# A change to a kernel

A Trainium2 kernel in raw Bass. Each change is traced through the code before it is run; then its result is given, and at the end why.

## The inputs

From the reference program:

~~~python
D_MODEL = 1024
BATCH = 1
SEQ = 512
DEPTH = 2
GRID_W = 64
CTX_LEN = 256
N_MIXERS = 2
N_FNET_LAYERS = (DEPTH + 1) // 2
N_RWKV_LAYERS = DEPTH // 2
N_VRES_LAYERS = N_RWKV_LAYERS - 1
FNET_GROUPS = 4
FNET_GROUP_DIM = D_MODEL // FNET_GROUPS
HEAD_SIZE = 64
N_HEADS = D_MODEL // HEAD_SIZE
D_DECAY_LORA = 64
D_AAA_LORA = 64
D_MV_LORA = 32
D_GATE_LORA = 128
N_DIRS = 2
N_EXPERTS = 16
D_EXPERT = 1024
CAPACITY_FACTOR = 2
NORM_EPS = 1e-6
LNX_EPS = 64e-5
HEAD_DIM = 64
N_GROUP_HEADS = 4
GROUP_WIDTH = N_GROUP_HEADS * HEAD_DIM
MIX_WIDTH = 4 * GROUP_WIDTH
MLA_Q_RANK = 256
MLA_KV_RANK = 128
MLA_NOPE = 64
MLA_ROPE = 32
MLA_V = 64
SWA_KV_HEADS = 2
SWA_WINDOW = 128
IDX_HEADS = 8
IDX_DIM = 32
DSA_TOPK = 256
FOX_HEADS = 4
D_FF = 4 * D_MODEL
ROPE_THETA = 10000.0
Q_BLOCK = 128
EPS = 1e-6
IN_WIDTH = sum(IN_SPLITS)
_drawn_inputs = setup_inputs
def setup_inputs(seed=0):
    out = dict(first_inputs(seed))
    for name, value in second_inputs(seed + 1).items():
        if name != "x":
            out[name + "_2"] = value
    return out
def setup_inputs(seed=0):
    import zlib
    import numpy as np
    out = dict(_drawn_inputs(seed))
    spreads = {}
    factors = {'ada_b': 3.033,
     'fnet_bo': 7.535,
     'rw_w1': 3.38,
     'rw_w2': 3.361,
     'rw_lnx_b': 8.0,
     'mla_q_norm_2': 8.0,
     'mla_kv_norm_2': 5.794,
     'swa_sinks_2': 8.0,
     'fox_b_f_2': 3.88}
    for name, (base, spread) in spreads.items():
        noise = np.random.default_rng([zlib.crc32(name.encode()), seed]).standard_normal(out[name].shape)
        drawn = base * np.exp(spread * noise) if base else spread * noise
        out[name] = __import__('jax').numpy.asarray(drawn.astype(out[name].dtype))
    for name, factor in factors.items():
        out[name] = (out[name] * factor).astype(out[name].dtype)
    return out
~~~

## The kernel

This version passes the check below. Parts that the changes do not touch are left out, as marked.

~~~python
import concourse.bass as bass
from concourse import mybir
from contextlib import ExitStack, contextmanager
import math
import numpy as np
D = 1024
KT = D // 128
NX, NC = 512, 256
NE = 16
CAPX, CAPC = 2 * NX // NE, 2 * NC // NE
FILL = CAPX + CAPC
HALF = 512
RING = 3
ADA_SLABS, FNET_SLABS, EXPERT_SLABS, RWKV_SLABS, LAYER_SLABS = 24, 4, 6, 10, 24
SLABS = ADA_SLABS + FNET_SLABS + 2 * NE * EXPERT_SLABS + RWKV_SLABS + 2 * LAYER_SLABS
WORK = 24 * 1024 + 256
LORA_SLAB = ADA_SLABS + FNET_SLABS + NE * EXPERT_SLABS + 7
CH, GC = 64, 4
NCH, NCX = (NX + NC) // CH, NX // CH
HEADS = 4
TOPK = 128
NEG = -1e30
F_TILES = 18
TM_W = 652
VEC = {}
# ... lines 26 to 30 left out
NVEC = _n
# ... lines 32 to 46 left out
PER = {
    "expert_ctx": dict(slab=12, filled=32, fed=7, asked=4, answered=4),
    "expert": dict(slab=12, filled=24, fed=7, asked=4, answered=4),
    "pair": dict(slab=0, filled=95, fed=27, asked=4, answered=4, afilled=62, masked=36),
    "layer": dict(slab=24, filled=271, fed=14, asked=22, answered=21, afilled=64, weighted=16, normalised=16),
    "ada": dict(slab=3, filled=0, fed=0, asked=0, answered=0),
}
class Tally:
    def __init__(self):
        self.n = 0
        self.loops = []
    def at(self, more=0):
        v = self.n + more
        for i, per in self.loops:
            v = i * per + v
        return v
def place_in(order, name):
    return order.index(name) + 1
class Side:
    def __init__(self, eng, K):
        self.eng, self.K = eng, K
        self.t = {k: Tally() for k in ("slab", "filled", "fed", "asked", "answered", "afilled", "masked", "weighted", "normalised")}
        self.bank, self.abank, self.width = 0, 0, 8
    def add(self, name):
        self.t[name].n += 1
        return 1
    def next(self, name):
        self.t[name].n += 1
        return self.t[name].at()
    def first_bank(self):
        self.bank = 0
        return self.t["filled"].at()
    def reuses(self):
        return self.bank >= self.width
    def reused(self):
        return self.t["filled"].at(1 - self.width)
    def next_bank(self):
        self.bank += 1
        return self.K.banks[(self.bank - 1) % self.width]
    def split_banks(self):
        self.bank, self.abank, self.width = 0, 0, 4
    def next_act_bank(self):
        self.abank += 1
        return self.K.banks[4 + (self.abank - 1) % 4]
    def act_reuses(self):
        return self.abank >= 4
    def act_reused(self):
        return self.t["afilled"].at(-3)
    def mask_value(self, i, no):
        return i * PER["pair"]["masked"] + no
    def group(self, order, name):
        i, per = self.pair
        return i * per[order] + (self.K.first[order] + place_in(self.K.orders[order], name))
    def slot(self):
        return self.t["slab"].n % RING
    def landed(self):
        turn = self.t["slab"]
        v = 16 * (turn.n // RING + 1)
        for i, per in turn.loops:
            v = i * (16 * per // RING) + v
        return v
    def next_slab(self):
        self.t["slab"].n += 1
        return self.K.ring[(self.t["slab"].n - 1) % RING]
    @contextmanager
    def loop(self, name, turns):
        first = {k: t.n for k, t in self.t.items()}
        with self.eng.Fori(0, turns) as i:
            for k, t in self.t.items():
                t.loops.append((i, PER[name].get(k, 0)))
            yield i
            for k, t in self.t.items():
                t.loops.pop()
                got = t.n - first[k]
                if got and got != PER[name].get(k, 0):
                    self.K.wrong.add((name, k, got))
                if got:
                    t.n = first[k] + PER[name].get(k, 0) * turns
def build(nc, slabs_d, vecs_d, tabs1_d, tabs2_d, aux_d, x_d, ctx_d, out_d, spill_d):
    f32 = mybir.dt.float32
    ALU = mybir.AluOpType
    ACT = mybir.ActivationFunctionType
    AX = mybir.AxisListType.X
    stack = ExitStack()
    with stack:
        def sb(name, shape):
            return stack.enter_context(nc.sbuf_tensor(name, shape, f32))
        def sem(name):
            return stack.enter_context(nc.semaphore(name))
# ... lines 136 to 142 left out
        work = sb("work", [128, WORK])
        ksum_t = sb("ksum_t", [128, NX])
        P = [stack.enter_context(nc.psum_tensor(f"bank{i}", [128, 512], f32)) for i in range(8)]
        slab_loaded = [sem(f"slab_loaded{s}") for s in range(RING)]
        filled_act, drained_act, masked, spilled, pe_steps, weighted, normalised = (sem(n) for n in ("filled_act", "drained_act", "masked", "spilled", "pe_steps", "weighted", "normalised"))
        slab_used, filled, drained, fed, mix_used = (sem(n) for n in ("slab_used", "filled", "drained", "fed", "mix_used"))
        asked, answered, tables_loaded, aux_loaded, stored = (sem(n) for n in ("asked", "answered", "tables_loaded", "aux_loaded", "stored"))
# ... lines 150 to 153 left out
        def vec(name):
            return vecs[:, VEC[name][0]:VEC[name][1]]
        def tab(name):
            return tabs1[:, TAB1[name][0]:TAB1[name][1]]
        def cut(whole, at, *shape):
            n = math.prod(shape)
            v = whole[:, at:at + n]
            if len(shape) == 2:
                v = v.rearrange("p (a b) -> p a b", a=shape[0])
            if len(shape) == 3:
                v = v.rearrange("p (a b c) -> p a b c", a=shape[0], b=shape[1])
            return v
        def flat(t):
            return t[:, :, :].rearrange("p a b -> p (a b)")
# ... lines 168 to 180 left out
        AB = cut(work, 0, 6, 4 * 512)
# ... lines 182 to 216 left out
        NT, MT, QB, QK, BK, AM = ([] for _ in range(6))
# ... lines 218 to 238 left out
        XX = [z.rearrange("p (x c n) -> p x c n", x=2, c=NCH) for z in (rxf[:, 0:1536], scaled[0])]
        X, XT = ([z[:, j, :, :] for z in XX] for j in range(2))
        T = MT
        NL = [rxf[:, 1536 + j * 768:1536 + (j + 1) * 768].rearrange("p (c n) -> p c n", c=NCH) for j in range(2)]
        WU = [z.rearrange("p (c n) -> p c n", c=NCH) for z in (rxf[:, 1536:3072], scaled[1])]
# ... lines 244 to 247 left out
        Z = [Zs[:, d * CH:(d + 1) * CH] for d in range(2)]
# ... lines 249 to 258 left out
        def tab2(name):
            return tabs2[:, TAB2[name][0]:TAB2[name][1]]
# ... lines 261 to 265 left out
        VA, o = cut(work, o, 4, 256), o + 4 * 256
        S, o = cut(work, o, HEADS, NX), o + HEADS * NX
        PT, o = cut(work, o, HEADS, NX), o + HEADS * NX
        assert o <= WORK, o
        up = cut(work, o2, 32, NX)
        sq2 = cut(work, o2, KT, NX)
        ring_in = flat(ring[(SLABS - 2 * LAYER_SLABS + 5) % RING])
        SS, PTs = ([z, cut(ring_in, j * HEADS * NX, HEADS, NX)] for j, z in enumerate((S, PT)))
        score, rest, keep = Fm[:, 0, :], Fm[:, 1, :], Fm[:, 2, :]
        cumk = rcf.rearrange("p (h n) -> p h n", h=HEADS)
        aux = hcf[:, 0:1280]
        pv = hcf[:, 1280:1307]
# ... lines 278 to 281 left out
        lfb = hcf[:, 1408:1920].rearrange("p (j n) -> p j n", j=4)
        rstd2 = PT[:, 0, :]
        OT = hx
        def heads(v):
            out = []
            for h in range(HEADS):
                r, r32 = 64 * (h % 2), 32 * h
                rows, rows32 = slice(r, r + 64), slice(r32, r32 + 32)
                if v == "mla":
                    out.append(([(QN, h // 2, KN, h // 2, rows), (QR, None, Fm, 16, rows32)],
                                (VA, 128 * (h // 2)), h // 2, rows))
                elif v == "swa":
                    out.append(([(Fm, 3 + h // 2, Fm, 5, rows)], (VT, 0), 2 + h // 2, rows))
                elif v == "dsa":
                    out.append(([(Fm, 6 + h // 2, Fm, 8 + h // 2, rows)], (VT, 128 + 128 * (h // 2)), 4 + h // 2, rows))
                else:
                    out.append(([(Fm, 12 + h // 2, Fm, 14 + h // 2, rows)], (VT, 384 + 128 * (h // 2)), 6 + h // 2, rows))
            return out
        SCALE = {"mla": 96 ** -0.5, "swa": 64 ** -0.5, "dsa": 64 ** -0.5, "fox": 64 ** -0.5}
        VARIANTS = ("mla", "swa", "dsa", "fox")
        ROPED = [(Fm, 3, 64), (Fm, 4, 64), (Fm, 5, 64), (Fm, 6, 64), (Fm, 7, 64), (Fm, 8, 64), (Fm, 9, 64),
                 (QR, None, 32), (Fm, 10, 32), (Fm, 11, 32), (Fm, 16, 32), (Fm, 17, 32)]
        def tile(t, j):
            return t if j is None else t[:, j, :]
        def span(v, i):
            return (128 * max(0, i - 1) if v == "swa" else 0), 128 * (i + 1)
        ATTENTION = [(v, i) for v in VARIANTS for i in range(4)]
        CHAIN = [tuple(range(NCH)), (3, 2, 1, 0) + tuple(range(NCH - 1, 3, -1))]
        BATCHES = [slice(GC * b, GC * b + GC) for b in range(3)]
        def gathers(ctx):
            return (range(0, 4), range(4, KT)) if ctx else (range(0, KT),)
        UNITS = [(d_, bi_, b_) for d_ in range(2) for bi_, b_ in enumerate(BATCHES)]
        PAIR_DVE = [("sum", 0), ("sum", 1)] + [("vt", b_) for b_ in range(3)]
# ... lines 315 to 318 left out
        PAIR_ACT = [("pre", d_, j_) for d_ in range(2) for j_ in range(4)]
# ... lines 320 to 323 left out
        def mask_no(d, l, b):
            return 6 * l + 3 * d + b + 1
        W_MIX = [(1, "w", 1, 1), (4, "a", 1, 1), (5, "g", 1, 1), (0, "r", 4, 2), (2, "k", 4, 2), (3, "v", 4, 2)]
# ... lines 327 to 344 left out
        def _(pe):
            me = Side(pe, K)
            t = me.t
            def mm(out, lhsT, rhs, k, n):
                return pe.matmul(out, lhsT, rhs, start=(k == 0), stop=(k == n - 1))
            def square_sums(parts):
                pe.wait_ge(fed, me.next("fed"))
                pe.wait_ge(drained, me.first_bank())
                for sq, n, w in parts:
                    if me.reuses():
                        pe.wait_ge(drained, me.reused())
                    b = me.next_bank()
                    for k in range(n):
                        m = mm(b[:, 0:w], ones, sq[:, k, 0:w], k, n)
                    m.then_inc(filled, me.add("filled"))
            def transposed(parts):
                if me.reuses():
                    pe.wait_ge(drained, me.reused())
                b = me.next_bank()
                for in_, rows, at in parts:
                    m = pe.transpose(b[0:in_.shape[1], at:at + rows], in_, ident[0:rows, 0:rows])
                m.then_inc(filled, me.add("filled"))
            def dense(src, segs, then=None):
                pe.wait_ge(slab_loaded[me.slot()], me.landed())
                w = me.next_slab()
                for j in range(4):
                    for h, n in segs:
                        if me.reuses():
                            pe.wait_ge(drained, me.reused())
                        b = me.next_bank()
                        for k in range(KT):
                            m = mm(b[:, 0:n], w[:, k, j * 128:(j + 1) * 128], h[:, k, :], k, KT)
                        m.then_inc(filled, me.add("filled"))
                pe.drain().then_inc(slab_used, 1)
# ... lines 379 to 409 left out
            for f in range(KT):
                g, half = f // 2, f % 2
                for seg, tiles in ((0, range(0, 4)), (1, range(4, 6))):
# ... lines 413 to 416 left out
                    for part in range(2):
                        for j, tt in enumerate(tiles):
# ... lines 419 to 421 left out
                            else:
                                rhs, wdt = wf[:, 1024 + (part * 2 + j) * 256:1024 + (part * 2 + j + 1) * 256], NC
                            m = mm(b[:, 0:wdt], AB[:, tt, at:at + 128], rhs, n, 2 * len(tiles))
                            n += 1
                    m.then_inc(filled, me.add("filled"))
# ... lines 427 to 431 left out
            def moe(l, ctx):
                tiles = 6 if ctx else 4
                S_ = CAPX + CAPC if ctx else CAPX
                W = NX + NC * ctx
# ... lines 436 to 438 left out
                def htile(k, tt):
                    return hx[:, k, tt * 128:(tt + 1) * 128] if tt < 4 else hc[:, k, (tt - 4) * 128:(tt - 3) * 128]
# ... lines 441 to 463 left out
                def bank():
                    pe.wait_ge(drained, me.reused())
                    return me.next_bank()
                def slab():
                    pe.wait_ge(slab_loaded[me.slot()], me.landed())
                    return me.next_slab()
# ... lines 470 to 553 left out
            me.next_slab()
            K.first = {"dve": t["filled"].n, "act": t["afilled"].n}
            K.orders = {"dve": PAIR_DVE, "act": PAIR_ACT}
            two = (slice(0, 64), slice(64, 128))
            def heads2(out, lhsT, rhs, k=0, n=1):
                for r in two:
                    m = pe.matmul(out[r], lhsT[r], rhs[r], start=(k == 0), stop=(k == n - 1))
                return m
            def turn2(out, in_):
                lower, upper = two
                pe.transpose(out[lower], in_[lower], eye2[lower])
                return pe.matmul(out[upper], in_[upper], eye2[upper], start=True, stop=True)
            with me.loop("pair", KT) as i:
                me.pair = (i, {"dve": PER["pair"]["filled"], "act": PER["pair"]["afilled"]})
                pe.wait_ge(fed, me.next("fed"))
                pe.wait_ge(drained, me.first_bank())
# ... lines 570 to 581 left out
                for d in range(2):
                    rows = two[d]
                    for lhsT, rhs in ((w2p, HW), (a2p, HA)):
                        for a, n in ((0, NC), (NC, NX)):
                            if me.act_reuses():
                                pe.wait_ge(drained_act, me.act_reused())
                            mm(me.next_act_bank()[:, 0:n], lhsT[rows, :], rhs[rows, a:a + n], 0, 1).then_inc(filled_act, me.add("afilled"))
                for d in range(2):
                    pe.wait_ge(fed, me.next("fed"))
                    for bi, b in enumerate(BATCHES):
# ... lines 592 to 604 left out
                        for c in range(GC):
                            at = CH * (b.start + c)
                            for q, src in enumerate((bd[d], kd[d])):
                                m = turn2(p[:, c * 128 + q * CH:c * 128 + (q + 1) * CH], src[:, at:at + CH])
                        m.then_inc(filled_act, me.add("afilled"))
                        pe.wait_ge(drained_act, me.act_reused())
                        p = me.next_act_bank()
                        pe.sem_inc(pe_steps)
                        for c in range(GC):
                            m = turn2(p[:, c * CH:(c + 1) * CH], ar[d][:, b.start + c, 0:CH])
                        m.then_inc(filled_act, me.add("afilled"))
                for d, bi, b in UNITS:
                    pe.wait_ge(drained, me.group("dve", ("MT", d, bi)))
# ... lines 618 to 620 left out
                    for c in range(GC):
                        m = heads2(p[:, c * CH:(c + 1) * CH], MT[d][:, b.start + c, :], Vt[:, b.start + c, :])
                    m.then_inc(filled_act, me.add("afilled"))
                for d, bi, b in UNITS:
                    pe.wait_ge(masked, me.mask_value(i, mask_no(d, 0, bi)))
# ... lines 626 to 631 left out
                for l in range(1, 6):
                    for d, bi, b in UNITS:
# ... lines 634 to 638 left out
                        for c in range(GC):
                            m = heads2(p[:, c * CH:(c + 1) * CH], NL[d][:, b.start + c, :], X[d][:, b.start + c, :])
                        m.then_inc(filled_act, me.add("afilled"))
                    for d, bi, b in UNITS:
                        pe.wait_ge(drained_act, me.group("act", ("T", d, l, bi)))
# ... lines 644 to 651 left out
                for d, bi, b in UNITS:
# ... lines 653 to 657 left out
                    for c in range(GC):
                        m = heads2(p[:, c * 128:(c + 1) * 128], XT[d][:, b.start + c, :], AM[d][:, b.start + c, :])
                    m.then_inc(filled_act, me.add("afilled"))
                for d, bi, b in UNITS:
                    pe.wait_ge(drained_act, me.group("act", ("WU", d, bi)))
# ... lines 663 to 718 left out
            with me.loop("layer", 2):
# ... lines 720 to 747 left out
                for tiles in ((0, 1), (2,)):
# ... lines 749 to 751 left out
                    for k, j in enumerate(tiles):
                        m = mm(b[:, :], ones, S[:, j, :], k, len(tiles))
                    m.then_inc(filled, me.add("filled"))
                pe.wait_ge(fed, me.next("fed"))
# ... lines 756 to 776 left out
                for tl, j, d in ROPED:
# ... lines 778 to 780 left out
                    mm(b[:, :], tab2(f"rot{d}"), tile(tl, j), 0, 1).then_inc(filled, me.add("filled"))
                for h in range(HEADS):
                    pe.wait_ge(fed, me.next("fed"))
                    if me.reuses():
                        pe.wait_ge(drained, me.reused())
                    b = me.next_bank()
                    for j in range(4):
                        at = 384 - 128 * j
                        m = mm(b[:, :], lfb[:, j, :], tab2("upto")[:, at:at + NX], j, 4)
                    m.then_inc(filled, me.add("filled"))
                pe.wait_ge(fed, me.next("fed"))
                pe.wait_ge(drained, me.first_bank())
                me.split_banks()
                def scores(v, i):
                    k0, k1 = span(v, i)
                    q = slice(128 * i, 128 * i + 128)
                    if v == "dsa" and i > 0:
                        for h in range(8):
                            rows = slice(32 * (h % 4), 32 * (h % 4) + 32)
                            pe.wait_ge(drained, me.reused())
                            mm(me.next_bank()[:, 0:k1], Fm[rows, 10 + h // 4, q], Fm[rows, 17, 0:k1], 0, 1).then_inc(filled, me.add("filled"))
                    for parts, _, _, _ in heads(v):
                        for qt, qj, kt_, kj, rows in parts:
                            if me.reuses():
                                pe.wait_ge(drained, me.reused())
                            b = me.next_bank()
                            mm(b[:, 0:k1 - k0], tile(qt, qj)[rows, q], tile(kt_, kj)[rows, k0:k1], 0, 1).then_inc(filled, me.add("filled"))
                scores(*ATTENTION[0])
                for u, (v, i) in enumerate(ATTENTION):
                    if u + 1 < len(ATTENTION):
                        scores(*ATTENTION[u + 1])
                    k0, k1 = span(v, i)
                    pe.wait_ge(normalised, me.next("normalised"))
                    for h in range(HEADS):
                        if me.act_reuses():
                            pe.wait_ge(drained_act, me.act_reused())
                        b = me.next_act_bank()
                        for a in range(0, k1 - k0, 128):
                            m = pe.transpose(b[:, a:a + 128], SS[u % 2][:, h, a:a + 128], ident)
                        m.then_inc(filled_act, me.add("afilled"))
                    for h, (_, (vt, vc), _, _) in enumerate(heads(v)):
                        pe.wait_ge(drained_act, me.t["afilled"].at(h + 1 - HEADS))
                        pe.wait_ge(drained, me.reused())
                        b = me.next_bank()
                        nk = (k1 - k0) // 128
                        for kk in range(nk):
                            m = mm(b[:, 0:128], vt[:, k0 // 128 + kk, vc:vc + 128], PTs[u % 2][:, h, kk * 128:(kk + 1) * 128], kk, nk)
                        m.then_inc(filled, me.add("filled"))
                me.width = 8
                pe.wait_ge(fed, me.next("fed"))
                pe.wait_ge(drained, me.first_bank())
                for _ in range(2):
                    dense(None, [(OT, NX)])
                square_sums([(sq2, KT, NX)])
                pe.wait_ge(fed, me.next("fed"))
                pe.wait_ge(drained, me.first_bank())
                for _ in range(8):
                    dense(None, [(hx, NX)])
                pe.wait_ge(fed, me.next("fed"))
                pe.wait_ge(drained, me.first_bank())
                for half in range(2):
                    banks = [me.next_bank() for _ in range(4)]
                    for kg in range(4):
                        pe.wait_ge(slab_loaded[me.slot()], me.landed())
                        w = me.next_slab()
# ... lines 846 to 853 left out
        def _(act):
            me = Side(act, K)
            t = me.t
            def root(x):
                act.wait_ge(asked, me.next("asked"))
                act.activation(x, x, ACT.Sqrt)
                act.drain().then_inc(answered, me.add("answered"))
# ... lines 861 to 864 left out
            def moe(l, ctx):
                tiles = 6 if ctx else 4
                S_ = CAPX + CAPC if ctx else CAPX
# ... lines 868 to 872 left out
                with me.loop("expert_ctx" if ctx else "expert", NE // 2):
                    me.bank += 2 * len(gathers(ctx)) + (4 if ctx else 2)
                    for _ in range(4):
                        b, _ = me.next_bank(), me.next_bank()
# ... lines 877 to 883 left out
            for what, dst in (("w", HW), ("g", HG)):
# ... lines 885 to 890 left out
                act.drain().then_inc(answered, me.add("answered"))
            with me.loop("pair", KT):
                me.split_banks()
                root(ksq)
                for d in range(2):
                    for q, dst in ((0, lw[d]), (1, bd[d])):
                        for a, n in ((0, NC), (NC, NX)):
                            act.wait_ge(filled_act, me.next("afilled"))
                            act.activation(dst[:, a:a + n], me.next_act_bank()[:, 0:n], ACT.Sigmoid, bias=pp[:, 2 * q + d:2 * q + d + 1])
                            act.drain().then_inc(drained_act, 1)
# ... lines 901 to 908 left out
                for d, bi, b in UNITS:
                    act.wait_ge(filled_act, me.next("afilled"))
                    act.activation(BK[d][:, b, :], me.next_act_bank()[:, :].rearrange("p (c n) -> p c n", c=GC), ACT.Copy)
                    act.drain().then_inc(drained_act, 1)
                    act.wait_ge(filled_act, me.next("afilled"))
                    act.activation(AM[d][:, b, 0:CH], me.next_act_bank()[:, 0:256].rearrange("p (c n) -> p c n", c=GC), ACT.Copy)
                    act.drain().then_inc(drained_act, 1)
                for d, bi, b in UNITS:
                    act.wait_ge(filled_act, me.next("afilled"))
                    act.activation(AM[d][:, b, CH:128], me.next_act_bank()[:, 0:256].rearrange("p (c n) -> p c n", c=GC), ACT.Copy)
                    act.drain().then_inc(drained_act, 1)
                for l in range(1, 6):
                    for d, bi, b in UNITS:
                        act.wait_ge(filled_act, me.next("afilled"))
                        act.activation(T[d][:, b, :], me.next_act_bank()[:, 0:256].rearrange("p (c n) -> p c n", c=GC), ACT.Copy)
                        act.drain().then_inc(drained_act, 1)
                for d, bi, b in UNITS:
                    act.wait_ge(filled_act, me.next("afilled"))
                    act.activation(WU[d][:, b, :], me.next_act_bank()[:, :].rearrange("p (c n) -> p c n", c=GC), ACT.Copy)
                    act.drain().then_inc(drained_act, 1)
# ... lines 929 to 934 left out
            act.wait_ge(asked, me.next("asked"))
            act.dma_start(tabs2, tabs2_d).then_inc(tables_loaded, 16)
            with me.loop("layer", 2) as l:
                act.wait_ge(asked, me.next("asked"))
                act.dma_start(aux, aux_d[l]).then_inc(aux_loaded, 16)
                root(rstd2)
                root(S[:, 0:2, :])
                act.wait_ge(asked, me.next("asked"))
                act.activation(le, le, ACT.Exp)
                act.drain().then_inc(answered, me.add("answered"))
                act.wait_ge(asked, me.next("asked"))
                act.activation(le, le, ACT.Ln)
                act.drain().then_inc(answered, me.add("answered"))
                me.split_banks()
                def exponentials(u):
                    v, i = ATTENTION[u]
                    n = span(v, i)[1] - span(v, i)[0]
                    act.wait_ge(asked, me.next("asked"))
                    for h in range(HEADS):
                        act.activation(SS[u % 2][:, h, 0:n], SS[u % 2][:, h, 0:n], ACT.Exp, bias=mxn[u % 2][:, h:h + 1], accum_out=sums[u % 2][:, h:h + 1])
                    if v == "swa":
                        act.activation(esink[u % 2], esink[u % 2], ACT.Exp)
                    act.drain().then_inc(answered, me.add("answered"))
                exponentials(0)
                for u, (v, i) in enumerate(ATTENTION):
                    if u + 1 < len(ATTENTION):
                        exponentials(u + 1)
                    n = span(v, i)[1] - span(v, i)[0]
                    for h in range(HEADS):
                        act.wait_ge(filled_act, me.next("afilled"))
                        act.activation(PTs[u % 2][:, h, 0:n], me.next_act_bank()[:, 0:n], ACT.Copy)
                        act.drain().then_inc(drained_act, 1)
                me.width = 8
                root(rstd2)
            root(rstd2)
            act.wait_ge(asked, me.next("asked"))
            act.dma_start(out_d.rearrange("(k p) t -> p k t", p=128), hx[:, :, :]).then_inc(stored, 16)
            act.wait_ge(stored, 16)
        @block.vector
        def _(v):
            me = Side(v, K)
            t = me.t
            def pass_on():
                v.memset(cell, 0.0)
            def tt(out, a, b, op):
                v.tensor_tensor(out, a, b, op)
            def ts(out, a, s1, op0, s2=None, op1=None):
                if op1 is None:
                    v.tensor_scalar(out, a, s1, None, op0)
                else:
                    v.tensor_scalar(out, a, s1, s2, op0, op1)
            def stt(out, a, s, b, op0, op1):
                v.scalar_tensor_tensor(out, a, s, b, op0, op1)
            def bc(x, *shape):
                return x.to_broadcast(list(shape))
            def inverse_roots(parts, root, eps):
                at = 0
                for w, n in parts:
                    v.wait_ge(filled, me.next("filled"))
                    b = me.next_bank()
                    ts(root[:, at:at + w], b[:, 0:w], 1.0 / n, ALU.mult, eps, ALU.add)
                    v.drain().then_inc(drained, 1)
                    at += w
                v.drain().then_inc(asked, me.add("asked"))
                v.wait_ge(answered, me.next("answered"))
                v.reciprocal(root[:, 0:at], root[:, 0:at])
                v.drain()
# ... lines 1002 to 1019 left out
            def modulated(l, which):
                return lambda k, j: (mod[:, l, 3 * which + 1, k, j:j + 1], mod[:, l, 3 * which, k, j:j + 1])
# ... lines 1022 to 1061 left out
            def moe(l, ctx):
                tiles = 6 if ctx else 4
                S_ = CAPX + CAPC if ctx else CAPX
                W = NX + NC * ctx
# ... lines 1066 to 1074 left out
                v.drain()
                tt(af, lg, bc(am.unsqueeze(2), 128, tiles, NE), ALU.subtract)
                v.drain().then_inc(drained, 1)
                v.drain().then_inc(asked, me.add("asked"))
# ... lines 1079 to 1126 left out
                def picks(first):
                    for j in range(2):
                        tt(pickx[j][:, :, :], bc(tab("iota_row")[:, 0:CAPX].unsqueeze(1), 128, 4, CAPX),
                           bc(stok[:, 0:4, bass.ds(first + j, 1)], 128, 4, CAPX), ALU.is_equal)
                        if ctx:
                            tt(pickc[j][:, :, :], bc(tab("iota_row")[:, CAPX:CAPX + CAPC].unsqueeze(1), 128, 2, CAPC),
                               bc(stok[:, 4:6, bass.ds(first + j, 1)], 128, 2, CAPC), ALU.is_equal)
                            v.tensor_copy(eselc[0:NE, j * CAPC:(j + 1) * CAPC], bc(ident[0:NE, bass.ds(first + j, 1)], NE, CAPC))
                        v.tensor_copy(eselx[0:NE, j * CAPX:(j + 1) * CAPX], bc(ident[0:NE, bass.ds(first + j, 1)], NE, CAPX))
                        v.tensor_copy(affe[:, j, 0:tiles].unsqueeze(2), aff_wide[:, 0:tiles, bass.ds(first + j, 1)])
                    v.drain().then_inc(fed, me.add("fed"))
# ... lines 1138 to 1142 left out
                with me.loop("expert_ctx" if ctx else "expert", NE // 2) as e:
                    for j in range(2):
                        for fs in gathers(ctx):
                            v.wait_ge(filled, me.next("filled"))
                            b = me.next_bank()
                            v.tensor_copy(xsT[j][:, fs[0]:fs[-1] + 1, 0:S_], b[:, 0:len(fs) * S_].rearrange("p (a b) -> p a b", a=len(fs)))
                            v.drain().then_inc(drained, 1)
                        v.drain().then_inc(fed, me.add("fed"))
# ... lines 1151 to 1204 left out
            def shifted(k):
                g = hxg[:, k, :, :]
                src, dst, edge = [
# ... lines 1208 to 1210 left out
                    ((slice(1, 8), slice(None)), (slice(0, 7), slice(None)), (slice(7, 8), slice(None)))][k // 2]
                tt(dxg[:, dst[0], dst[1]], g[:, src[0], src[1]], g[:, dst[0], dst[1]], ALU.subtract)
                ts(dxg[:, edge[0], edge[1]], g[:, edge[0], edge[1]], -1.0, ALU.mult)
                c = hc[:, k, :]
                s, d, e = ((slice(0, NC - 1), slice(1, NC), slice(0, 1)) if k < KT // 2 else
                           (slice(1, NC), slice(0, NC - 1), slice(NC - 1, NC)))
                tt(dc[:, d], c[:, s], c[:, d], ALU.subtract)
                ts(dc[:, e], c[:, e], -1.0, ALU.mult)
            stream = 0
# ... lines 1220 to 1269 left out
            v.wait_ge(spilled, 16)
            with me.loop("pair", KT) as p:
                me.pair = (p, {"dve": PER["pair"]["filled"], "act": PER["pair"]["afilled"]})
                v.tensor_copy(pp[:, 0:9], rwp[:, bass.ds(p, 1), :].rearrange("p a b -> p (a b)"))
                for q, dst in enumerate((w2p, a2p, g2p)):
# ... lines 1275 to 1301 left out
                for d in range(2):
# ... lines 1303 to 1312 left out
                    if d == 1:
                        tt(L3, bc(ET3, 128, NCH, CH), L3, ALU.subtract)
                        v.drain()
                        tt(Lc[d], Lc[d], lw[d], ALU.add)
                        v.drain()
                    tt(E1[d], Lc[d], lw[d], ALU.subtract)
                    v.drain().then_inc(asked, me.add("asked"))
                    tt(kd[d][:, 0:NC], kd[d][:, 0:NC], kc, ALU.mult)
# ... lines 1321 to 1336 left out
                for d, bi, b in UNITS:
                    xb = slice(b.start - GC, b.stop - GC)
                    for dst, mask, q in ((NT[d], None, QB[d]), (MT[d], tab("strict")[:, d * CH:(d + 1) * CH], QK[d])):
                        v.wait_ge(filled, me.next("filled"))
                        p3 = me.next_bank()[:, :].rearrange(chunked, c=GC)
                        if mask is None:
                            v.tensor_copy(dst[:, b, :], p3[:, :, 0:CH])
                        else:
                            tt(dst[:, b, :], p3[:, :, 0:CH], bc(mask.unsqueeze(1), 128, GC, CH), ALU.mult)
                        if bi:
                            tt(q[:, xb, :], p3[:, :, CH:128], bc(tab("incl")[:, d * CH:(d + 1) * CH].unsqueeze(1), 128, GC, CH), ALU.mult)
# ... lines 1348 to 1427 left out
                v.drain()
                tt(Y, Y, ksum, ALU.add)
                v.drain()
                tt(rx, Y, tb, ALU.mult)
                v.drain()
            me.width = 8
            v.drain().then_inc(asked, me.add("asked"))
            v.wait_ge(spilled, 32)
            v.drain().then_inc(slab_used, 3)
            v.drain().then_inc(fed, me.add("fed"))
            me.first_bank()
            for f in range(KT):
                v.wait_ge(filled, me.next("filled"))
                b = me.next_bank()
                stt(resx[:, f, :], b[:, :], mod[:, 1, 2, f, 0:1], resx[:, f, :], ALU.mult, ALU.add)
                v.drain().then_inc(drained, 1)
            v.drain()
            moe(1, False)
            v.drain()
            norm([segx], [sqx], rstd, lambda k, j: (vec("final_g")[:, k:k + 1], None))
            v.drain()
            v.tensor_copy(resx[:, :, :], hx[:, :, :])
            v.drain().then_inc(asked, me.add("asked"))
            v.wait_ge(tables_loaded, 80)
            with me.loop("layer", 2) as l:
                v.tensor_copy(pv, layer2[:, bass.ds(l, 1), :].rearrange("p a b -> p (a b)"))
                v.drain().then_inc(asked, me.add("asked"))
                segs = [(resx, hx, NX, 0)]
                norm(segs, [sq2], rstd2, lambda k, j: (pv[:, k:k + 1], None))
                v.drain().then_inc(fed, me.add("fed"))
                me.first_bank()
                for f in range(F_TILES):
                    v.wait_ge(filled, me.next("filled"))
                    b = me.next_bank()
                    v.tensor_copy(Fm[:, f, :], b[:, :])
                    v.drain().then_inc(drained, 1)
                for c0, n in ((0, 256), (256, TM_W - 256)):
                    for i in range(4):
                        v.wait_ge(filled, me.next("filled"))
                        b = me.next_bank()
                        v.tensor_copy(VT[:, i, c0:c0 + n], b[:, 0:n])
                        v.drain().then_inc(drained, 1)
                v.drain()
                tt(S[:, 0:3, :], Fm[:, 0:3, :], Fm[:, 0:3, :], ALU.mult)
                v.drain().then_inc(fed, me.add("fed"))
                me.first_bank()
                inverse_roots([(NX, 256), (NX, 128)], S[:, 0:2, :].rearrange("p a b -> p (a b)"), 1e-6)
                for k in range(3):
                    stt(Fm[:, k, :], Fm[:, k, :], pv[:, 16 + k:17 + k], S[:, k // 2, :], ALU.mult, ALU.mult)
# ... lines 1477 to 1483 left out
                v.wait_ge(answered, me.next("answered"))
                stt(lf, lf, 0.0, le, ALU.min, ALU.subtract)
                v.wait_ge(aux_loaded, l * 16 + 16)
                pass_on()
# ... lines 1488 to 1500 left out
                for dst, j, d in ROPED:
# ... lines 1502 to 1504 left out
                    tt(S[:, 0, :], b[:, :], tab2(f"sin{d}"), ALU.mult)
                    v.drain().then_inc(drained, 1)
                    tt(x, x, tab2(f"cos{d}"), ALU.mult)
                    v.drain()
                    tt(x, x, S[:, 0, :], ALU.add)
                    v.drain()
                for h in range(HEADS):
                    v.tensor_copy(lfb, bc(lf[:, :, h:h + 1], 128, 4, 128))
                    v.drain().then_inc(fed, me.add("fed"))
                    v.wait_ge(filled, me.next("filled"))
                    b = me.next_bank()
                    v.tensor_copy(cumk[:, h, :], b[:, :])
                    v.drain().then_inc(drained, 1)
                v.drain().then_inc(fed, me.add("fed"))
                me.split_banks()
                def weights(u):
                    v.wait_ge(answered, me.next("answered"))
                    if ATTENTION[u][0] == "swa":
                        tt(sums[u % 2], sums[u % 2], esink[u % 2], ALU.add)
                        v.drain()
                    v.reciprocal(sums[u % 2], sums[u % 2])
                    v.drain().then_inc(weighted, 1)
                def logits(u):
                    va, i = ATTENTION[u]
                    S, PT = SS[u % 2], PTs[u % 2]
                    k0, k1 = span(va, i)
                    n = k1 - k0
                    causal = tab2("causal")[:, 384 - 128 * i + k0:384 - 128 * i + k1]
                    mask = causal
                    if va == "swa":
                        mask = tab2("window")[:, 384 - 128 * i + k0:384 - 128 * i + k1]
                    before = u - 1
                    if va == "dsa" and i > 0:
                        sc, rs = score[:, 0:n], rest[:, 0:n]
                        for h in range(8):
                            v.wait_ge(filled, me.next("filled"))
                            b = me.next_bank()
                            wcol = VT[:, i, 640 + h:641 + h]
                            ts(rs if h else sc, b[:, 0:n], 0.0, ALU.max, wcol, ALU.mult)
                            v.drain().then_inc(drained, 1)
                            if before >= 0:
                                weights(before)
                                before = -1
                            if h:
                                tt(sc, sc, rs, ALU.add)
                                v.drain()
                        tt(rs, sc, causal, ALU.add)
                        for _ in range(TOPK // 8):
                            v.drain()
                            v.max(t8, rs)
                            v.drain()
                            v.match_replace(rs, t8, rs, -3e38)
                        v.drain()
                        ts(keep[:, 0:n], rs, -2e38, ALU.is_gt, NEG, ALU.mult)
                        v.drain()
                        mask = keep[:, 0:n]
                    for h, (parts, _, _, _) in enumerate(heads(va)):
                        if va == "fox":
                            tt(PT[:, h, 0:n], causal, cumk[:, h, 0:n], ALU.subtract)
                            v.drain()
                            mask = PT[:, h, 0:n]
                        v.wait_ge(filled, me.next("filled"))
                        b = me.next_bank()
                        stt(S[:, h, 0:n], b[:, 0:n], SCALE[va], mask, ALU.mult, ALU.add)
                        v.drain().then_inc(drained, 1)
                        if before >= 0:
                            weights(before)
                            before = -1
                        if len(parts) == 2:
                            v.wait_ge(filled, me.next("filled"))
                            b = me.next_bank()
                            stt(S[:, h, 0:n], b[:, 0:n], SCALE[va], S[:, h, 0:n], ALU.mult, ALU.add)
                            v.drain().then_inc(drained, 1)
                    v.tensor_reduce(mx[u % 2], S[:, :, 0:n], AX, ALU.max)
                    v.drain()
                    if va == "swa":
                        tt(mx[u % 2], mx[u % 2], pv[:, 19:23], ALU.max)
                        v.drain()
                        tt(esink[u % 2], pv[:, 19:23], mx[u % 2], ALU.subtract)
                    ts(mxn[u % 2], mx[u % 2], -1.0, ALU.mult)
                    v.drain().then_inc(asked, me.add("asked"))
                logits(0)
                for u, (va, i) in enumerate(ATTENTION):
                    if u + 1 < len(ATTENTION):
                        logits(u + 1)
                    else:
                        weights(u)
                    for _, _, ot, rows in heads(va):
                        v.wait_ge(filled, me.next("filled"))
                        b = me.next_bank()
                        v.tensor_copy(OT[rows, ot, 128 * i:128 * i + 128], b[rows, 0:128])
                        v.drain().then_inc(drained, 1)
                me.width = 8
                v.drain().then_inc(slab_used, 1)
                v.drain().then_inc(fed, me.add("fed"))
                me.first_bank()
                for f in range(KT):
                    v.wait_ge(filled, me.next("filled"))
                    b = me.next_bank()
                    tt(resx[:, f, :], resx[:, f, :], b[:, :], ALU.add)
                    v.drain().then_inc(drained, 1)
                v.drain()
                norm(segs, [sq2], rstd2, lambda k, j: (pv[:, 8 + k:9 + k], None))
                v.drain().then_inc(fed, me.add("fed"))
                me.first_bank()
                for f in range(32):
                    v.wait_ge(filled, me.next("filled"))
                    b = me.next_bank()
                    ts(up[:, f, :], b[:, :], 0.0, ALU.max)
                    v.drain().then_inc(drained, 1)
                    tt(up[:, f, :], up[:, f, :], up[:, f, :], ALU.mult)
                v.drain().then_inc(fed, me.add("fed"))
                me.first_bank()
                for f in range(KT):
                    v.wait_ge(filled, me.next("filled"))
                    b = me.next_bank()
                    tt(resx[:, f, :], resx[:, f, :], b[:, :], ALU.add)
                    v.drain().then_inc(drained, 1)
# ... lines 1623 to 1626 left out
        def _(pool):
            me = Side(pool, K)
            with me.loop("pair", KT) as i:
                me.pair = (i, {"dve": PER["pair"]["filled"], "act": PER["pair"]["afilled"]})
                for l in range(6):
                    m = [levels[:, d, l, :].unsqueeze(1).to_broadcast([128, GC, CH]) for d in range(2)]
# ... lines 1633 to 1644 left out
            with me.loop("layer", 2):
                for u, (va, i) in enumerate(ATTENTION):
                    n = span(va, i)[1] - span(va, i)[0]
                    pool.wait_ge(weighted, me.next("weighted"))
                    pool.tensor_tensor(SS[u % 2][:, :, 0:n], SS[u % 2][:, :, 0:n], sums[u % 2].unsqueeze(2).to_broadcast([128, HEADS, n]), ALU.mult)
                    pool.drain().then_inc(normalised, 1)
        if K.wrong:
            raise ValueError(f"counts of the loops: {sorted(K.wrong)}")
def shape_tables():
# ... lines 1654 to 1688 left out
    q = p[:, None]
    t2["causal"] = np.where(x <= q, 0.0, NEG)
    t2["window"] = np.where((x <= q) & (q - x < 128), 0.0, NEG)
    t2["upto"] = (x >= q) * 1.0
# ... lines 1693 to 1697 left out
    def seq(T):
        m = np.arange(T)
        a = 2 * np.pi * (np.outer(m, m) % T) / T
        r = 1.0 / math.sqrt(T * 256)
        both = np.stack([np.cos(a) * r, -np.sin(a) * r])
        return both.reshape(2, T // 128, 128, T).transpose(2, 0, 1, 3).reshape(128, -1)
# ... lines 1704 to 1707 left out
def lay_out(i):
# ... lines 1709 to 1713 left out
    def add(w):
        nonlocal n
        k, cols = w.shape
        for c in range(0, cols, 512):
            part = w[:, c:c + 512]
            slabs[n].reshape(128, 8, 512)[:, 0:k // 128, 0:part.shape[1]] = part.reshape(k // 128, 128, -1).transpose(1, 0, 2)
            n += 1
    def moe(l):
        for e in range(0, NE, 2):
            for j in range(2):
                for h in range(2):
                    add(g["moe_wg"][l, e + j][:, 512 * h:512 * h + 512])
                    add(g["moe_wu"][l, e + j][:, 512 * h:512 * h + 512])
            for h in range(2):
                for j in range(2):
                    add(g["moe_wd"][l, e + j][:, 512 * h:512 * h + 512])
# ... lines 1730 to 1749 left out
    order = np.concatenate([acq, ackv, bq[swap], bk, cq, ck, cqi, dq, dk, np.tile(akr, 4), np.tile(cki, 4), bv, cv, dv, cw, df])
# ... lines 1751 to 1765 left out
    def tiles(v):
        return v.reshape(-1, 128).T
    def rows(v):
        return np.broadcast_to(v.reshape(1, -1), (128, v.size))
# ... lines 1770 to 1784 left out
def kernel(**inputs):
# ... lines 1786 to 1791 left out
    args = [nc.dram_tensor(name, a.shape, _mybir.dt.from_np(a.dtype), kind="ExternalInput").ap() for name, a in arrays.items()]
    out = nc.dram_tensor("outT", (D, NX), _mybir.dt.float32, kind="ExternalOutput").ap()
    spill = nc.dram_tensor("spill", (128, KT * NX), _mybir.dt.float32, kind="Internal").ap()
# ... lines 1795 to 1798 left out
~~~

## The check

Each version is built for the chip and then run in the instruction-level simulator with its race detector on. The run must end, and the outputs must be finite and agree with the reference within bounds. A version can fail by a data race, a semaphore race, a deadlock, NaN or inf, wrong values, a read of memory that it has not written, or a refusal by the build. The simulator fills memory that was never written with NaN and refuses most reads of bytes that still belong to an earlier tile. The race detector takes semaphore waits and drains, with what follows from them, as order. Queue order serves between TensorE's matmuls and transposes, except in the row-tile case below; on another engine it does not order a compute instruction's write after an earlier compute instruction's read, whatever the distance. It also counts as data races, when nothing orders them, two engines on one PSUM bank and 32-partition quadrant, reads included; two matmuls from different row tiles of one tiling mode into one bank and quadrant; and two Pool instructions in which different Q7 cores both read or both write the same 16 partitions, the cores being counted from each operand's start partition. A wait on an engine's compute instruction covers its earlier compute instructions. Most reads of SBUF or PSUM bytes last written under another tensor's name are refused, padding included.

## Change 1, to the kernel above

~~~diff
--- before.py
+++ after.py
@@ -806,9 +806,8 @@
                             b = me.next_bank()
                             mm(b[:, 0:k1 - k0], tile(qt, qj)[rows, q], tile(kt_, kj)[rows, k0:k1], 0, 1).then_inc(filled, me.add("filled"))
                 scores(*ATTENTION[0])
+                scores(*ATTENTION[1])
                 for u, (v, i) in enumerate(ATTENTION):
-                    if u + 1 < len(ATTENTION):
-                        scores(*ATTENTION[u + 1])
                     k0, k1 = span(v, i)
                     pe.wait_ge(normalised, me.next("normalised"))
                     for h in range(HEADS):
@@ -818,6 +817,8 @@
                         for a in range(0, k1 - k0, 128):
                             m = pe.transpose(b[:, a:a + 128], SS[u % 2][:, h, a:a + 128], ident)
                         m.then_inc(filled_act, me.add("afilled"))
+                    if u + 2 < len(ATTENTION):
+                        scores(*ATTENTION[u + 2])
                     for h, (_, (vt, vc), _, _) in enumerate(heads(v)):
                         pe.wait_ge(drained_act, me.t["afilled"].at(h + 1 - HEADS))
                         pe.wait_ge(drained, me.reused())
@@ -956,14 +957,15 @@
                         act.activation(esink[u % 2], esink[u % 2], ACT.Exp)
                     act.drain().then_inc(answered, me.add("answered"))
                 exponentials(0)
+                exponentials(1)
                 for u, (v, i) in enumerate(ATTENTION):
-                    if u + 1 < len(ATTENTION):
-                        exponentials(u + 1)
                     n = span(v, i)[1] - span(v, i)[0]
                     for h in range(HEADS):
                         act.wait_ge(filled_act, me.next("afilled"))
                         act.activation(PTs[u % 2][:, h, 0:n], me.next_act_bank()[:, 0:n], ACT.Copy)
                         act.drain().then_inc(drained_act, 1)
+                    if u + 2 < len(ATTENTION):
+                        exponentials(u + 2)
                 me.width = 8
                 root(rstd2)
             root(rstd2)
@@ -1526,14 +1528,13 @@
                     v.drain().then_inc(weighted, 1)
                 def logits(u):
                     va, i = ATTENTION[u]
-                    S, PT = SS[u % 2], PTs[u % 2]
+                    S = SS[u % 2]
                     k0, k1 = span(va, i)
                     n = k1 - k0
                     causal = tab2("causal")[:, 384 - 128 * i + k0:384 - 128 * i + k1]
                     mask = causal
                     if va == "swa":
                         mask = tab2("window")[:, 384 - 128 * i + k0:384 - 128 * i + k1]
-                    before = u - 1
                     if va == "dsa" and i > 0:
                         sc, rs = score[:, 0:n], rest[:, 0:n]
                         for h in range(8):
@@ -1542,9 +1543,6 @@
                             wcol = VT[:, i, 640 + h:641 + h]
                             ts(rs if h else sc, b[:, 0:n], 0.0, ALU.max, wcol, ALU.mult)
                             v.drain().then_inc(drained, 1)
-                            if before >= 0:
-                                weights(before)
-                                before = -1
                             if h:
                                 tt(sc, sc, rs, ALU.add)
                                 v.drain()
@@ -1559,17 +1557,16 @@
                         v.drain()
                         mask = keep[:, 0:n]
                     for h, (parts, _, _, _) in enumerate(heads(va)):
+                        if u >= 2:
+                            v.wait_ge(filled_act, me.next("afilled"))
                         if va == "fox":
-                            tt(PT[:, h, 0:n], causal, cumk[:, h, 0:n], ALU.subtract)
+                            tt(S[:, h, 0:n], causal, cumk[:, h, 0:n], ALU.subtract)
                             v.drain()
-                            mask = PT[:, h, 0:n]
+                            mask = S[:, h, 0:n]
                         v.wait_ge(filled, me.next("filled"))
                         b = me.next_bank()
                         stt(S[:, h, 0:n], b[:, 0:n], SCALE[va], mask, ALU.mult, ALU.add)
                         v.drain().then_inc(drained, 1)
-                        if before >= 0:
-                            weights(before)
-                            before = -1
                         if len(parts) == 2:
                             v.wait_ge(filled, me.next("filled"))
                             b = me.next_bank()
@@ -1584,17 +1581,20 @@
                     ts(mxn[u % 2], mx[u % 2], -1.0, ALU.mult)
                     v.drain().then_inc(asked, me.add("asked"))
                 logits(0)
+                logits(1)
+                weights(0)
                 for u, (va, i) in enumerate(ATTENTION):
                     if u + 1 < len(ATTENTION):
-                        logits(u + 1)
-                    else:
-                        weights(u)
+                        weights(u + 1)
+                    if u + 2 < len(ATTENTION):
+                        logits(u + 2)
                     for _, _, ot, rows in heads(va):
                         v.wait_ge(filled, me.next("filled"))
                         b = me.next_bank()
                         v.tensor_copy(OT[rows, ot, 128 * i:128 * i + 128], b[rows, 0:128])
                         v.drain().then_inc(drained, 1)
                 me.width = 8
+                me.t["afilled"].n += 2 * HEADS
                 v.drain().then_inc(slab_used, 1)
                 v.drain().then_inc(fed, me.add("fed"))
                 me.first_bank()
~~~

### Trace

1. The hunks, in the diff's order.
 - PE: `scores(*ATTENTION[1])` moves ahead of the loop. Inside it, `scores(u + 2)` follows the transposes of u and precedes the PV matmuls of u. This touches banks 0-3, `filled` and `drained`.
 - ACT: `exponentials(1)` is hoisted, and `exponentials(u + 2)` follows the PT copies of u. This touches SS, sums, esink, `asked` and `answered`.
 - DVE `logits`: the `before`/`weights` calls go. A wait `filled_act >= me.next("afilled")` per head appears for u >= 2. The fox mask scratch moves from PT to S.
 - DVE loop: `logits(0)`, `logits(1)`, `weights(0)`, then per trip `weights(u + 1)`, `logits(u + 2)` and the PV copies. At the end `afilled.n += 2 * HEADS`.

2. Does the fill order on banks 0-3 still match? PE fills scores0, scores1, scores2, PV0, scores3, PV1, ..., scores15, PV13, PV14, PV15. DVE drains logits0, logits1, logits2, PV0, logits3, PV1, ..., PV15. Each fill meets its own drain, and totals per layer are unchanged, so `filled` stays at 271. `me.reused()` is a count three fills back and follows the same sequence. Closed.

3. Is there a cycle? Trip u=0: DVE has done `weights(0)` ahead of its loop, after the answer to exp 0, and Pool normalises 0. PE transposes 0 and ACT copies PT 0. DVE `weights(1)` needs exp 1, which ACT did before its loop. `logits(2)` needs the transposes of 0 and scores2, both ahead of PV0 on PE. ACT exp 2 needs `asked` from logits 2, after the PT copies of 0. Trip u=1: `weights(2)` needs exp 2, which is available. PV0 needs `drained_act` for copies 0. Middle trip u=7: `weights(8)` needs exp 8, which follows the copies of 6 and `asked` of logits 8. Last trips: u=14 does `weights(15)`, and u=15 does only the PV copies. No cycle appears.

4. Other buffers of parity u % 2.
 - `sums[0]`: exp 2 writes it after the PT copies of 0, which wait on the transposes of 0, which wait on Pool's `normalised`. Pool's read is therefore finished.
 - `mxn[0]`: logits 2 rewrites it after `weights(0)` waited on exp 0's answer.
 - `esink`: `weights(u)` reads it and drains before `logits(u + 2)` writes it.
 - `PTs[0]`: the copies of 2 wait on the transposes of 2, issued after PV0 on PE. A wait on an engine's compute instruction covers its earlier compute instructions.
 - PV's wait `me.t["afilled"].at(h + 1 - HEADS)` sees no `afilled` added by `scores`, so its value is unchanged.

5. What orders the DVE write of `SS[u % 2]` in logits(u+2) after Pool's normalisation and PE's transposes of u? For mla, swa and dsa, the first write of S is `stt(S[:, h, 0:n], b[:, 0:n], ...)`, after `v.wait_ge(filled, me.next("filled"))` on a score of u+2. PE issues that score after the transposes of u, and covering earlier PE work gives the order whatever the new `filled_act` wait does. For fox, head 0 writes `tt(S[:, h, 0:n], causal, cumk[:, h, 0:n], ALU.subtract)` before the `filled` wait of its unit. There only the new `filled_act` wait protects. Heads 1 to 3 come after head 0's `filled` wait and are covered.

6. What value does that wait carry? `Side.__init__` makes a fresh `self.t` per engine, so DVE has its own `afilled` tally. Semaphore `filled_act` counts PE's fills from the start of the kernel. Printed PE additions in the pair loop: 8 "pre", 12 for BK and AM, 6, 30 and 6, in all 62, matching `PER["pair"]["afilled"]`. Over KT = 8 trips that is 496 before the layer loop.

7. Does DVE's tally reach 496? `loop` ends with `if got: t.n = first[k] + PER[name].get(k, 0) * turns`, so an engine that adds nothing in a loop keeps its old count. All 62 pair fills are consumed on ACT by `act.wait_ge(filled_act, me.next("afilled"))`, and those consuming lines are printed. The printed DVE pair lines call only `me.next("filled")`. DVE sets `me.pair`, and `me.group` yields positions from `K.first` without touching any tally. No printed DVE line before this change adds `afilled`, and the diff seeds none. DVE lines 1275-1301, 1303-1312, 1321-1336 and 1348-1427 are left out, so a hidden addition cannot be excluded. On the printed lines the base is 0.

8. The count check inside the layer loop: DVE adds 14 * 4 = 56 by waits and 8 at the end, 64, equal to `PER["layer"]["afilled"]`. `K.wrong` stays empty and the build raises nothing. The check compares only the increase within the loop, so a missing base of 496 goes unnoticed.

9. Values by hand, l = 0. Unit 2, head 0 waits for `filled_act >= 1`, and unit 12, head 0 for 10 * 4 + 1 = 41. The semaphore already holds at least 496 then. The right value for the first head of unit 10's transposes would be 496 + 41 = 537. In l = 1 DVE's value is 64 higher, 105, still below 496. Every one of these waits passes at once.

10. Does anything else order unit 12's head-0 write after unit 10's readers? DVE order: trip 9 does `weights(10)`, logits 11 and the PV copies of 9; trip 10 does `weights(11)` and then logits 12. The PV9 `filled` wait covers PE only through PV9, and the transposes of 10 come after it. `weights(11)` waits on exp 11, which follows the PT copies of 9 on ACT, so it reaches only the transposes of 9. Pool's multiply of `SS[0]` for unit 10 starts from `weighted`, and DVE never waits on `normalised`. Thus `tt(S[:, 0, 0:128], ...)` can run beside Pool's in-place multiply and PE's `pe.transpose(..., SS[u % 2][:, h, a:a + 128], ident)` on the same bytes, unordered. A late read would also take mask values for probabilities.

11. Remaining places. The fox `stt` reads `mask = S[:, h, 0:n]` and writes the same range, element for element, after a drain. Its operands are one PSUM tensor and one SBUF tensor, which is legal. No new name is introduced. Units 2 to 11 remain safe by step 5.

12. Weighing: the first fault is at unit 12, head 0 of the first layer. On the printed lines no schedule has an edge there, so a race detector working from waits and drains should report it ahead of any output comparison. What remains open is whether an omitted DVE line brings its `afilled` to 496. If one does, the wait is exact and the rest closes, which would mean a pass. The forecast is a data race on SS between the fox mask write and Pool's multiply or PE's transposes.

Verdict before the run: it fails with a data race (chance of passing: 22 in 100).

### Result

The version failed with a data race.

~~~text
RaceCondition: Single-core race (core 0)
WRITE(work) without proper synchronization with prior op READ(work) which is PE instruction #19728, but this WRITE is only synchronized with PE instructions through #19727.
Prior Instruction I-6021 :  PE Matmult wait:S[drained_act]>=R[PE_tmp_5985] out=[dt.float32@bank4_set:[[512, 128], [1, 128]]] in=[dt.float32@tabs1_sb_set:[[2338, 128], [1, 128]], dt.float32@work_set+20400:[[24832, 128], [1, 128]]] start_tensor_calc=True stop_tensor_calc=True is_transpose=True tile_size=(128, 128) tile_position=(0, 0) 
Current Instruction I-12141 : DVE TensorTensor wait:S[filled_act]>=R[DVE_tmp_12138] out=[dt.float32@work_set+20400:[[24832, 128], [1, 128]]] in=[dt.float32@work_set+2688:[[24832, 128], [1, 128]], dt.float32@resc_set:[[2048, 128], [1, 128]]] op=AluOpType.subtract 
~~~

## Trying a fix

Steps 6 to 10 found this. The DVE TensorTensor at `work` 20400, reading head 0 of `cumk` in `resc`, is unit 12's fox mask. PE #19728 is unit 10's first transpose; PV9 ends at #19727. DVE's `afilled` lacks the layer base that PE's tally has.

~~~diff
--- before.py
+++ after.py
@@ -806,4 +806,5 @@
                             b = me.next_bank()
                             mm(b[:, 0:k1 - k0], tile(qt, qj)[rows, q], tile(kt_, kj)[rows, k0:k1], 0, 1).then_inc(filled, me.add("filled"))
+                K.first["layer"] = me.t["afilled"].n
                 scores(*ATTENTION[0])
                 scores(*ATTENTION[1])
@@ -1452,4 +1453,5 @@
             v.drain().then_inc(asked, me.add("asked"))
             v.wait_ge(tables_loaded, 80)
+            me.t["afilled"].n = K.first["layer"]
             with me.loop("layer", 2) as l:
                 v.tensor_copy(pv, layer2[:, bass.ds(l, 1), :].rearrange("p a b -> p (a b)"))
~~~

DVE now starts from PE's own count, so unit 12 head 0 waits for unit 10's head-0 transposes, which already waited on Pool. Those transposes need only `weights(10)` and earlier copies, all ahead of that wait, so no cycle appears. The seed precedes the loop, so its increase stays 64. The risks are that the blocks are not traced in printed order, which the use of `K.first` makes unlikely, and a hidden second race. Chance of passing: 88 in 100.

The patched version passed the check.

The race is gone, so the run supports taking PE's count as the base; it was not run on a chip. The patch cures the fault: head 0's write now follows the transposes. "need only `weights(10)` and earlier copies" is too narrow: PE first passes `scores(11)` and PV9, which wait on `drained`, though for drains ahead of that wait too. No part of the change is given up, and no second printed place needs mending.

## Why change 1 failed

The deciding rule, a count from the wrong base, comes from the code: a wait orders only what its value reaches, and `loop` advances an engine's tally only `if got`. In the kernel before the change the mask went to PT, and S was first written after a `filled` wait. A chip is exposed too: the Trainium skill's architecture overview calls unsynced concurrent access a real hazard. Whether values go wrong there is not run.

The trace in hindsight. The forecast was right. Steps 6, 7 and 9 decided it, with step 10 giving the missing order, and they hold apart from one remark in step 7. Step 7's remark that the printed vector lines of the pair loop call only `me.next("filled")` is too narrow, since they also call `me.add("asked")`; that call leaves `afilled` alone.

Step 7 left open whether left-out vector lines raise the tally. The failure shows that the wait did not cover the read, and the patched version, which takes the base from PE's own count, passed. That run does not by itself show the base to be 496. Step 12 left open Pool's multiply or PE's transpose as the partner; the message names the transpose. The Pool side is the same fault, and the repaired wait closes it through `normalised`.

To carry over. When a change makes an engine wait on a semaphore it never waited on before, check that the value it waits for includes every earlier increment of that semaphore, inside loops or outside them; here the per-loop count check compared only the increase and missed the base.
